# A change to a kernel

A Trainium2 kernel in Tile. Each change is traced through the code before it is run; then its result is given, and at the end why.

## The inputs

From the reference program:

~~~python
D_MODEL = 1024
BATCH = 1
SEQ = 256
DEPTH = 2
N_MIXERS = 2
HEAD_DIM = 64
FOX_HEADS = D_MODEL // HEAD_DIM
DIL_HEADS = D_MODEL // HEAD_DIM
DIL_CONFIGS = ((128, 1), (512, 4), (2048, 16))
N_DIL_GROUPS = len(DIL_CONFIGS)
ROPE_THETA = 500000.0
ROPE_DIM = HEAD_DIM // 4
D_FF = 2816
Q_BLOCK = 128
EPS = 1e-6
MACARON_WEIGHT = 0.5
N_SUBLAYERS = 3
N_FOX_LAYERS = (DEPTH + 1) // 2
N_DIL_LAYERS = DEPTH // 2
FOX_IN = 3 * FOX_HEADS * HEAD_DIM + FOX_HEADS
DIL_IN = N_DIL_GROUPS * 3 * DIL_HEADS * HEAD_DIM
kernel_name = "hybrid_fox_dilated_macaron_adaln"
_drawn_inputs = setup_inputs
def setup_inputs(seed: int = 0) -> dict:
    key = jax.random.key(seed)
    ks = jax.random.split(key, 20)
    D = D_MODEL
    nrm = jax.random.normal
    x = nrm(ks[0], (BATCH, SEQ, D), jnp.float32)
    c = nrm(ks[1], (BATCH, D), jnp.float32)
    offs = jax.random.randint(ks[2], (BATCH, 1), 0, 4096, dtype=jnp.int32)
    positions = (offs + jnp.arange(SEQ, dtype=jnp.int32)[None, :]).astype(jnp.int32)
    mod_w = nrm(ks[3], (DEPTH, D, N_SUBLAYERS * 3 * D), jnp.float32) * (0.5 * D ** -0.5)
    mod_b = nrm(ks[4], (DEPTH, N_SUBLAYERS * 3 * D), jnp.float32) * 0.01
    norm_g = 1.0 + 0.02 * nrm(ks[5], (DEPTH, N_SUBLAYERS, D), jnp.float32)
    ffn_w_gate = nrm(ks[6], (DEPTH, 2, D, D_FF), jnp.float32) * D ** -0.5
    ffn_w_up = nrm(ks[7], (DEPTH, 2, D, D_FF), jnp.float32) * D ** -0.5
    ffn_w_down = nrm(ks[8], (DEPTH, 2, D_FF, D), jnp.float32) * D_FF ** -0.5
    fox_w_in = nrm(ks[9], (N_FOX_LAYERS, D, FOX_IN), jnp.float32) * D ** -0.5
    fox_b_f = jax.random.uniform(ks[10], (N_FOX_LAYERS, FOX_HEADS), jnp.float32, 1.0, 6.0)
    fox_q_g = 1.0 + 0.02 * nrm(ks[11], (N_FOX_LAYERS, HEAD_DIM), jnp.float32)
    fox_k_g = 1.0 + 0.02 * nrm(ks[12], (N_FOX_LAYERS, HEAD_DIM), jnp.float32)
    fox_w_out = nrm(ks[13], (N_FOX_LAYERS, FOX_HEADS * HEAD_DIM, D), jnp.float32) * (FOX_HEADS * HEAD_DIM) ** -0.5
    dil_w_in = nrm(ks[14], (N_DIL_LAYERS, D, DIL_IN), jnp.float32) * D ** -0.5
    dil_q_g = 1.0 + 0.02 * nrm(ks[15], (N_DIL_LAYERS, N_DIL_GROUPS, HEAD_DIM), jnp.float32)
    dil_k_g = 1.0 + 0.02 * nrm(ks[16], (N_DIL_LAYERS, N_DIL_GROUPS, HEAD_DIM), jnp.float32)
    dil_w_out = nrm(ks[17], (N_DIL_LAYERS, DIL_HEADS * HEAD_DIM, D), jnp.float32) * (DIL_HEADS * HEAD_DIM) ** -0.5
    return {"x": x, "c": c, "positions": positions, "mod_w": mod_w, "mod_b": mod_b,
            "norm_g": norm_g, "ffn_w_gate": ffn_w_gate, "ffn_w_up": ffn_w_up,
            "ffn_w_down": ffn_w_down, "fox_w_in": fox_w_in, "fox_b_f": fox_b_f,
            "fox_q_g": fox_q_g, "fox_k_g": fox_k_g, "fox_w_out": fox_w_out,
            "dil_w_in": dil_w_in, "dil_q_g": dil_q_g, "dil_k_g": dil_k_g, "dil_w_out": dil_w_out}
def setup_inputs(seed=0):
    import zlib
    import numpy as np
    out = dict(_drawn_inputs(seed))
    spreads = {}
    factors = {'mod_b': 5.295,
     'norm_g': 8.0,
     'fox_q_g': 8.0,
     'fox_k_g': 8.0,
     'dil_q_g': 8.0,
     'dil_k_g': 8.0}
    for name, (base, spread) in spreads.items():
        noise = np.random.default_rng([zlib.crc32(name.encode()), seed]).standard_normal(out[name].shape)
        drawn = base * np.exp(spread * noise) if base else spread * noise
        out[name] = __import__('jax').numpy.asarray(drawn.astype(out[name].dtype))
    for name, factor in factors.items():
        out[name] = (out[name] * factor).astype(out[name].dtype)
    return out
~~~

## The kernel

This version passes the check below. Parts that the changes do not touch are left out, as marked.

~~~python
import heapq
from collections import deque
from contextlib import ExitStack
import concourse.bass as bass
import concourse.tile as tile
from concourse import mybir
from concourse._compat import with_exitstack
F32 = mybir.dt.float32
F32R = mybir.dt.float32r
I32 = mybir.dt.int32
BF16 = mybir.dt.bfloat16
AF = mybir.ActivationFunctionType
OP = mybir.AluOpType
AX = mybir.AxisListType
P = 128
D = 1024
S = 256
NT = S // P
KT = D // P
DFF = 2816
NF = DFF // P
H = 16
HD = 64
HG = 4
ROPE = 8
lo8, hi8 = slice(0, ROPE), slice(ROPE, 2 * ROPE)
OPEN_PE = 0
OPEN_GROUPS = (2, 2, 2, 2)
# ... lines 29 to 36 stand in the diff
DIL_PV = 14
WBUFS = 7
LAG = 4
FIRST = 4
TURN1 = 3
PUMP_FFN = 50
PUMP_FOX = 32
# ... lines 44 to 50 stand in the diff
RI_DELAY = 1
SLACK = 50000.0
AT_LEAST = 2
BEHIND = 2
SLIP = 1000.0
REL = 1
QUIET0 = 5
QUIET1 = 0
QUIETM = 8
HEAD_GAP = 2
MODS_A = ((0, 0, 2), (0, 1, 0), (0, 1, 1))
MODS_FOX = ((0, 1, 2), (0, 2, 0), (0, 2, 1))
MODS_B = ((0, 2, 2), (1, 0, 0), (1, 0, 1))
MODS_B2 = ((1, 0, 2), (1, 1, 0), (1, 1, 1))
# ... lines 65 to 70 stand in the diff
EPS = 1e-6
NEG = -1.0e30
BIG = 3.0e38
MAGIC = 12582912.0
INV_FREQ = ("0x1.0000000000000p+0", "0x1.8d275e0000000p-3", "0x1.3411900000000p-5", "0x1.ddee9c0000000p-8",
            "0x1.72ba440000000p-10", "0x1.1f91f00000000p-12", "0x1.be21880000000p-15", "0x1.5a0f4e0000000p-17")
INV_2PI = (0.1591796875, -2.4743378162384033e-05, -1.0300027497578412e-09)
TWO_PI = 6.283185307179586
PI_IN = 3.1415925
@with_exitstack
def trunk_kernel(ctx, tc, x_in, c_in, positions, mod_w, mod_b, norm_g, w_gate, w_up, w_down,
                 fox_w_in, fox_b_f, fox_q_g, fox_k_g, fox_w_out,
                 dil_w_in, dil_q_g, dil_k_g, dil_w_out, out, n_sub=6):
    nc = tc.nc
    const = ctx.enter_context(tc.tile_pool(name="const", bufs=1))
    main = ctx.enter_context(tc.tile_pool(name="main", bufs=1))
    rawp = ctx.enter_context(tc.tile_pool(name="raw", bufs=1))
    wp = ctx.enter_context(tc.tile_pool(name="wp", bufs=WBUFS))
    dp = ctx.enter_context(tc.tile_pool(name="dp", bufs=1, space=bass.MemoryType.DRAM))
    ps = ctx.enter_context(tc.tile_pool(name="ps", bufs=1, space=bass.MemoryType.PSUM))
    engines = mybir.EngineType
    ctx.enter_context(tc.manual_schedule(engines={engines.PE, engines.SP}))
    def in_order(on=True):
        return tc.manual_schedule(engines={engines.DVE, engines.Activation, engines.Pool}) if on else ExitStack()
    clock = {"pe": 0.0, "dve": 0.0, "act": 0.0}
    def size(ap):
        n = 1
        for d in ap.shape[1:]:
            n *= d
        return n
    def pe_cost(name, out, ins):
        if name == "transpose":
            return size(out) * 0.86
        return size(out) / 2.4 * (4 if ins[0].dtype == F32 else 1) + 5
    class Timed:
        def __init__(self, key, engine, cost):
            self.key, self.engine, self.cost = key, engine, cost
        def __getattr__(self, name):
            fn = getattr(self.engine, name)
            def run(*args, **kw):
                out = args[0] if args else kw["out"]
                if self.key != "pe":
                    clock[self.key] = max(clock[self.key], clock["pe"] - SLIP)
                clock[self.key] += self.cost(name, out, args[1:])
                return fn(*args, **kw)
            return run
    pe = Timed("pe", nc.tensor, pe_cost)
    dve = Timed("dve", nc.vector, lambda name, out, ins: size(out) * 1.045 + 65)
    act = Timed("act", nc.scalar, lambda name, out, ins: size(out) * 0.92 + 30)
    def late(key):
        return clock[key] > clock["pe"] + SLACK
    def bank():
        return ps.tile([P, 512], F32, tag="bank", bufs=8, name="bank")
    def bank4():
        return ps.tile([P, 4, P], F32, tag="bank", bufs=8, name="bank4")
    now = [0]
    events = []
    def at(delay, fn, mod=False):
        heapq.heappush(events, (now[0] + delay, seq(), fn, mod))
# ... lines 130 to 138 left out
    def spread_out(delay, steps):
        def run():
            try:
                next(steps)
                at(2, run)
            except StopIteration:
                pass
        at(delay, run)
    def dram(t, off, ap):
        return bass.AP(tensor=t.tensor, offset=t.offset + off, ap=ap)
    ident = const.tile([P, P], F32, name="ident")
    nc.gpsimd.memset(ident, 0.0)
    nc.gpsimd.affine_select(out=ident, in_=ident, compare_op=OP.not_equal, fill=1.0, base=0,
                            pattern=[[-1, P]], channel_multiplier=1)
    ones = const.tile([P, P], F32R, name="ones")
    nc.gpsimd.memset(ones.bitcast(F32), 1.0)
    mhalf = const.tile([P, 8], F32, name="mhalf")
# ... lines 156 to 161 left out
    ccols = const.tile([P, 1, KT], F32, name="ccols")
    gbcol = const.tile([P, 3, KT], F32, name="gbcol")
    ccol, (g00, shift_b, scale_b) = ccols[:, 0, :], (gbcol[:, i, :] for i in range(3))
    quiet = [0, 0]
    class Weights:
# ... lines 167 to 182 left out
        def split_hi(self):
# ... lines 184 to 186 left out
            act.copy(wh, self.raws[self.hi])
# ... lines 188 to 211 left out
        def release(self):
            def run():
                self.live -= 1
            at(REL, run)
    weights = Weights()
    mods = {}
    class Mods:
        def __init__(self, order):
            self.steps = [(v, k) for v in order for k in range(KT)]
            self.loaded, self.done, self.open = 0, 0, 0
# ... lines 222 to 229 left out
        def bias(self, step):
            if step < len(self.steps):
                l, s, j = self.steps[step][0]
                col = (s * 3 + j) * D
                nc.sync.dma_start(self.bias_tile[0:1, :], mod_b[l:l + 1, col:col + D])
        def load(self):
            if self.loaded < len(self.steps):
                (l, s, j), k = self.steps[self.loaded]
# ... lines 238 to 242 left out
        def run(self):
            v, k = self.steps[self.done]
# ... lines 245 to 250 left out
            dve.scalar_tensor_tensor(acc, raw, ccol[:, k:k + 1], self.bias_tile if k == 0 else acc,
                                           op0=OP.mult, op1=OP.add)
            self.done += 1
            self.load()
            if k == 0:
                self.bias(self.done - 1 + KT)
# ... lines 257 to 263 left out
        def finish(self, v, acc):
            def hi():
                if weights.live >= WBUFS:
                    return at(1, hi)
# ... lines 268 to 270 left out
                act.copy(ah, acc)
                at(1, lambda: lo(ah, al))
            def lo(ah, al):
                dve.tensor_sub(al, acc, ah.bitcast(F32))
                for h in range(2):
                    sl = slice(h * 512, (h + 1) * 512)
                    at(MOD_DELAY, lambda sl=sl, h=h: spread(sl, ah[:, sl], al[:, sl], h))
            def spread(sl, ah, al, h):
                dst = mods[v]
                bp = bank()
                pe.matmul(bp, ones, ah, start=True, stop=False)
                pe.matmul(bp, ones, al, start=False, stop=True)
                if v[2] == 1:
                    dve.scalar_tensor_tensor(dst[:, sl], bp, 1.0, dst[:, sl], op0=OP.add, op1=OP.mult)
                elif v[2] == 2 and v[1] != 1:
                    act.activation(dst[:, sl], bp, AF.Copy, scale=0.5)
                else:
                    act.copy(dst[:, sl], bp)
# ... lines 289 to 291 left out
            at(1, hi)
    class Pump:
        def __init__(self, vectors, units):
            self.n, self.units, self.done, self.seen = len(vectors) * KT, units, 0, 0
# ... lines 296 to 298 left out
        def go(self, want, force=False):
            if self.done < want and now[0] >= quiet[1] and (
                    force or self.done < want - BEHIND or not late("dve")):
                if vectors.open and vectors.steps[vectors.done][1] == 0:
                    return
                vectors.run()
                self.done += 1
        def flush(self):
            while self.done < self.n or vectors.open:
# ... lines 308 to 310 left out
    def mm3(o, ah, al, wh, wl, first, last):
        pe.matmul(o, ah, wh, start=first, stop=False)
        pe.matmul(o, ah, wl, start=False, stop=False)
        pe.matmul(o, al, wh, start=False, stop=last)
# ... lines 315 to 318 left out
    def rms_scale(ss):
        ms = main.tile([P, 1], F32, tag="msq", bufs=4, name="msq")
        dve.scalar_tensor_tensor(ms, ss[:, 0:1], EPS, ss[:, 1:2], op0=OP.add, op1=OP.add)
# ... lines 322 to 324 left out
    class Boundary:
        def __init__(self, t, ys, l, s):
            self.t, self.ys, self.gate = t, ys, mods[l, s, 2]
            self.next = (l, s + 1) if s < 2 else (l + 1, 0)
            self.last = self.next[0] * 3 + self.next[1] >= n_sub
            self.ss = main.tile([P, 2], F32, tag="ss", bufs=4, name="ss")
            self.g, self.u = {}, {}
        def half(self, h):
            return slice(h * 512, (h + 1) * 512)
# ... lines 334 to 336 left out
        def add(self, h):
            t, sl = self.t, self.half(h)
            dve.tensor_add(x[t][:, sl], x[t][:, sl], self.g[h])
            if self.last:
# ... lines 341 to 344 left out
        def gain(self, h):
            if not self.last:
                self.u[h] = main.tile([P, 512], F32, tag="u", bufs=3, name="u")
                dve.tensor_mul(self.u[h], x[self.t][:, self.half(h)], mods[self.next + (1,)][:, self.half(h)])
        def root(self):
            if not self.last:
                self.rs = rms_scale(self.ss)
        def scale(self, h):
            if not self.last:
                dve.scalar_tensor_tensor(self.u[h], self.u[h], self.rs, mods[self.next + (0,)][:, self.half(h)],
                                               op0=OP.mult, op1=OP.add)
        def turn(self, h, low=True):
            if self.last:
                return
            t, tp, ks = self.t, bank4(), slice(h * 4, (h + 1) * 4)
            for k in range(4):
                pe.transpose(tp[:, k, :], self.u[h][:, k * P:(k + 1) * P], ident)
            act.copy(hTh[t][:, ks, :], tp)
            self.low = lambda: dve.tensor_sub(hTl[t][:, ks, :], tp, hTh[t][:, ks, :].bitcast(F32))
            if low:
                self.low()
# ... lines 366 to 385 left out
    def out_phase(n_k, ah, al, l, s, pump, ready=None):
        ys = [[bank() for _ in range(2)] for _ in range(NT)]
        def products(k, w, t, halves=(0, 1)):
            while ready is not None and (k, t) not in ready:
                tick()
            for h in halves:
                sl = slice(h * 512, (h + 1) * 512)
# ... lines 393 to 408 left out
        b0.add(0)
        b0.gain(0)
# ... lines 411 to 413 left out
        b0.add(1)
        b0.gain(1)
# ... lines 416 to 418 left out
        at(3, lambda: b0.turn(0, False))
        at(4, lambda: b0.turn(1, False))
        at(2, lambda: b1.gated(0))
        at(3, lambda: b1.add(0))
        at(3, lambda: b0.last or b0.low())
# ... lines 424 to 427 left out
        b1.add(1)
        b1.gain(0)
        b1.root()
        b0.last or b0.low()
        b1.gain(1)
        b1.scale(0)
        b1.scale(1)
        at(TURN1, lambda: b1.turn(0))
        at(TURN1 + 1, lambda: b1.turn(1))
# ... lines 437 to 448 left out
    def ffn(l, i, s, pool, n_first, new_mods, permute=False, opening=None):
# ... lines 450 to 452 left out
        def proj(lead=0):
            o = [bank() for _ in range(NT)]
# ... lines 455 to 464 left out
        def evacuate(dh, dl, src):
            act.copy(dh, src)
            dve.tensor_sub(dl, src, dh.bitcast(F32))
        def combine(t, c0, n, sg, up):
            dve.tensor_mul(sg[:, 0:n], sg[:, 0:n], up)
            def turn():
                nb = n // P
                tp = bank4()
                for b in range(nb):
                    pe.transpose(tp[:, b, :], sg[:, b * P:(b + 1) * P], ident)
                ks = slice(c0 // P, c0 // P + nb)
                if permute:
                    half = P // NT
                    src = tp[:, 0:nb, :].rearrange("p b (j r) -> p r b j", r=NT)
                    dh, dl = (a[:, :, ks, t * half:(t + 1) * half] for a in (aTh, aTl))
                else:
                    src = tp[:, 0:nb, :]
                    dh, dl = (a[:, t, ks, :] for a in (aTh, aTl))
                evacuate(dh, dl, src)
            at(ACT_DELAY + t, turn)
# ... lines 485 to 503 left out
    def open_trunk(wg, wu, pool):
# ... lines 505 to 515 left out
        def columns(rows, n, cols):
            cps = bank()
            pe.transpose(cps[:, 0:n * KT], rows, ident[0:n * KT, 0:n * KT])
            dve.tensor_copy(cols.rearrange("p a k -> p (a k)"), cps[:, 0:n * KT])
        columns(c8, 1, ccols)
        xT = pool.tile([P, NT, KT, P], F32, name="xT")
        outs = [[bank() for _ in range(NT)] for _ in range(3)]
# ... lines 523 to 528 left out
        def normalize(t):
# ... lines 530 to 533 left out
            def half(h):
# ... lines 535 to 537 left out
                for k in range(4):
                    pe.transpose(tp[:, k, :], xn[:, k * P:(k + 1) * P], ident)
                act.copy(xT[:, t, h * 4:(h + 1) * 4, :], tp)
# ... lines 541 to 549 left out
        def load_weights(q):
            k0, n = groups[q]
            for k in range(k0, k0 + n):
                rows = slice(k * P, (k + 1) * P)
# ... lines 554 to 561 left out
        def split(key):
# ... lines 563 to 565 left out
            act.copy(wh, raw)
# ... lines 567 to 571 left out
        def reduce(q, rows, extra=()):
            n = groups[q][1]
            for k in rows:
# ... lines 575 to 577 left out
                else:
                    dve.scalar_tensor_tensor(accs[q, k % 2], raws[q, k], ccol[:, k:k + 1], accs[q, k % 2],
                                                   op0=OP.mult, op1=OP.add)
                if extra:
                    extra.pop(0)()
        def modulate(q, between):
            k0, n = groups[q]
            cp = bank()
            terms = [(raws[q, k], ccol[:, k:k + 1]) for k in range(KT - OPEN_PE, KT)]
            terms += [(accs[q, i], ones.bitcast(F32)[:, 0:1]) for i in range(2)]
            for j in range(2):
                for i in range(n):
                    for m, (a, c) in enumerate(terms):
                        pe.matmul(cp[:, n * j + i:n * j + i + 1], a[:, j, i * P:(i + 1) * P], c,
                                         start=m == 0, stop=m == len(terms) - 1)
            between()
            ks = slice(k0, k0 + n)
            sb = pool.tile([P, 2, 2], F32, tag="sb", bufs=4, name="sb")
            dve.scalar_tensor_tensor(sb[:, 1, 0:n], cp[:, n:2 * n], 1.0, scale_b[:, ks], op0=OP.add, op1=OP.add)
            dve.tensor_mul(sb[:, 1, 0:n], sb[:, 1, 0:n], g00[:, ks])
            dve.tensor_add(sb[:, 0, 0:n], cp[:, 0:n], shift_b[:, ks])
            hk = pool.tile([P, NT, 2, P], F32, tag="hk", bufs=2, name="hk")
            for i in range(n):
                dve.tensor_scalar(hk[:, :, i, :], xT[:, :, k0 + i], sb[:, 1, i:i + 1], sb[:, 0, i:i + 1],
                                        op0=OP.mult, op1=OP.add)
            for t in range(NT):
                opened[0] = act.copy(hTh[t][:, ks, :], hk[:, t, 0:n])
# ... lines 605 to 622 left out
                if not uses[key]:
                    weights.release()
            tick()
        def keys(q):
            k0, n = groups[q]
            return [kw for k in range(k0, k0 + n) for kw in ([(0, k), (1, k)] if k % 2 == 0 else [(0, k)])]
        nq = len(groups)
        head, rest = range(0, OPEN_HEAD), range(OPEN_HEAD, KT - OPEN_PE)
        load_mod(0, range(KT))
        load_weights(0)
        halves = normalize(0) + normalize(1)
        reduce(0, range(KT - OPEN_PE), halves)
        columns(gb8, 3, gbcol)
        backlog = []
        for q in range(nq):
            todo = keys(q)
            if q:
                load_weights(q)
                reduce(q, rest)
            def between():
                split(todo.pop(0))
            modulate(q, between)
            while todo:
                split(todo.pop(0))
            if q + 1 < nq:
                load_mod(q + 1, range(KT))
                reduce(q + 1, head)
            else:
                weights.start()
            for piece in backlog:
                products(piece)
            todo = pieces(q)
            cut = len(todo) if q == nq - 1 else max(0, len(todo) - OPEN_HOLD)
            for piece in todo[:cut]:
                products(piece)
            backlog = todo[cut:]
        return outs
    def causal(ap, nblk, base):
        nc.gpsimd.affine_select(out=ap, in_=ap, compare_op=OP.is_ge, fill=NEG, base=base,
                                pattern=[[-1, nblk * P]], channel_multiplier=1)
    def head_norm(o, pool, then):
        sq = pool.tile([P, 8, HD], F32, tag="sq", bufs=1, name="sq")
        act.activation(sq.rearrange("p a b -> p (a b)"), o, AF.Square, scale=0.125)
        ms = pool.tile([P, 8], F32, tag="hms", bufs=3, name="hms")
        dve.tensor_reduce(ms, sq, axis=AX.X, op=OP.add)
        nc.gpsimd.tensor_scalar(ms, ms, EPS, None, op0=OP.add)
        rs = pool.tile([P, 8], F32, tag="hrs", bufs=3, name="hrs")
        nc.gpsimd.tensor_tensor(rs, ms, mhalf, op=OP.pow)
        def scale():
            qn = pool.tile([P, 8, HD], F32, tag="qn", bufs=2, name="qn")
            dve.tensor_tensor(qn, o.rearrange("p (a b) -> p a b", b=HD),
                                    rs[:, :, None].to_broadcast([P, 8, HD]), op=OP.mult)
            then(qn)
        at(HEAD_GAP, scale)
    def head_transpose(qn, qT, kT, t, gain):
        tp = bank4()
        for b in range(4):
            pe.transpose(tp[:, b, :], qn[:, 2 * b:2 * b + 2, :].rearrange("p a b -> p (a b)"), ident)
# ... lines 681 to 687 stand in the diff
        pts = {}
        def scores(i, t):
            n, m = mask(t)
            lg = bank()
            logits(i, t, lg)
            lo = pool.tile([P, 512], F32, tag="lo", bufs=LO_BUFS, name="lo")
            nm = pool.tile([P, 1], F32, tag="nm", bufs=4, name="nm")
            dve.tensor_tensor_reduce(out=lo[:, 0:n], in0=lg[:, 0:n], in1=m, scale=-1.0, scalar=BIG,
                                           op0=OP.add, op1=OP.min, accum_out=nm)
            act.activation(lo[:, 0:n], lo[:, 0:n], AF.Exp, bias=nm, scale=-1.0,
                                 accum_out=sums[:, t, i:i + 1])
            pts[i, t] = lo
        def turn(i, t):
            n, _ = mask(t)
            nb = n // P
            lo = pts[i, t]
            tp = bank4()
            for b in range(nb):
                pe.transpose(tp[:, b, :], lo[:, b * P:(b + 1) * P], ident)
            pt = pool.tile([P, 4, P], F32, tag="pt", bufs=4, name="pt")
            act.copy(pt[:, 0:nb, :], tp[:, 0:nb, :])
            pts[i, t] = pt
        def values(i, t):
            if ob[0] is None:
                ob[0] = ps.tile([P, HG // 2, NT, P], F32, tag="bank", bufs=8, name="obank")
            o = ob[0][(i % 2) * HD:(i % 2 + 1) * HD, i // 2, t, :]
            vb = vblk(i, t)
            for b, v in enumerate(vb):
                pe.matmul(o, v, pts[i, t][:, b, :], start=b == 0, stop=b == len(vb) - 1)
        def close():
            ri = pool.tile([P, NT, HG], F32, tag="ri", bufs=2, name="ri")
            dve.reciprocal(ri, sums)
            wide = pool.tile([P, NT, HG, HD], F32, tag="on", bufs=2, name="wide")
            act.copy(wide, ri[:, :, :, None].to_broadcast([P, NT, HG, HD]))
            at(RI_DELAY, lambda: normalize(wide))
        def normalize(wide):
            rb = ps.tile([P, HG // 2, NT, P], F32, tag="bank", bufs=8, name="rbank")
            for pair in range(HG // 2):
                for t in range(NT):
                    cols = wide[:, t, 2 * pair:2 * pair + 2, :].rearrange("p a b -> p (a b)")
                    pe.matmul(rb[:, pair, t, :], cols, ident, start=True, stop=True)
            on = pool.tile([P, HG // 2, NT, P], F32, tag="on", bufs=2, name="on")
            act.copy(on, rb)
            dve.tensor_mul(on, ob[0], on)
            ks = slice(2 * g, 2 * g + 2)
            for t in range(NT):
                act.copy(oTh[t][:, ks, :], on[:, :, t, :])
                dve.tensor_sub(oTl[t][:, ks, :], on[:, :, t, :], oTh[t][:, ks, :].bitcast(F32))
                done.update(((2 * g, t), (2 * g + 1, t)))
# ... lines 737 to 745 stand in the diff
            for c0, n in cols:
                r.append((raw[:, :, c:c + n], w[u * kk * P:(u + 1) * kk * P, c0:c0 + n].rearrange("(k p) n -> p k n", p=P)))
                c += n
            return r
        for u in range(KT // kk):
            weights.plan.append(([kk, sum(n for _, n in cols)], lambda raw, u=u: loads(raw, u)))
    def in_proj(width, kk, pump, n_first=0):
        o = [bank() for _ in range(NT)]
        def products(u, wt, t):
            for i in range(kk):
                k = u * kk + i
                mm3(o[t][:, 0:width], hTh[t][:, k, :], hTl[t][:, k, :], wt[0][:, i, :], wt[1][:, i, :],
                    k == 0, k == KT - 1)
        two_tiles(KT // kk, n_first, products, pump)
        return o
    def fox_tables():
        masks = []
        for t in range(NT):
            m = const.tile([P, (t + 1) * P], F32, name=f"fmask{t}")
            nc.gpsimd.memset(m, 0.0)
            causal(m, t + 1, t * P)
            masks.append(m)
        tri = const.tile([P, P], F32, name="tri")
        nc.gpsimd.memset(tri, -1.0)
        nc.gpsimd.affine_select(out=tri, in_=tri, compare_op=OP.is_ge, fill=0.0, base=0,
# ... lines 771 to 778 stand in the diff
                nc.sync.dma_start(gcol[r * HD:(r + 1) * HD, i:i + 1], gsrc.rearrange("o d -> d o"))
        bf = const.tile([P, NT, H], F32, name="bf")
        for t in range(NT):
            nc.sync.dma_start(bf[:, t, :], dram(fox_b_f, 0, [[0, P], [1, H]]))
        yield
        gain = const.tile([P, 1], F32, name="fgain")
        dve.scalar_tensor_tensor(gain, gcol[:, 0:1], HD ** -0.5, gcol[:, 1:2], op0=OP.mult, op1=OP.mult)
        tabs["fox"] = masks, tri, neg1, idr, gain, bf
    def plan_fox():
        w = fox_w_in[0]
        for kind, g in FOX_ORDER:
            if kind == "v":
                plan_in(w, [(2 * D + g * GW, GW)] + ([(3 * D, H)] if g == 0 else []), 2 if g == 0 else 4)
            else:
                plan_in(w, [(g * GW, GW), (D + g * GW, GW)], 2)
        plan_out(KT, fox_w_out[0])
    def fox(l, pool, n_first):
        pump = Pump(MODS_FOX, PUMP_FOX)
        masks, tri, neg1, idr, gain, bf = tabs["fox"]
# ... lines 798 to 806 stand in the diff
                dve.tensor_add(z[:, t, :], v[t][:, GW:GW + H], bf[:, t, :])
            e = pool.tile([P, NT, H], F32, name="fe")
            dve.scalar_tensor_tensor(e, z, -1.0, z, op0=OP.mult, op1=OP.max)
            act.activation(e, e, AF.Exp, scale=-1.0)
            u = pool.tile([P, NT, H], F32, name="fu")
            ln = pool.tile([P, NT, H], F32, name="fln")
            d = pool.tile([P, NT, H], F32, name="fd")
            ru = pool.tile([P, NT, H], F32, name="fru")
            def log():
                dve.tensor_scalar(u, e, 1.0, None, op0=OP.add)
                act.activation(ln, u, AF.Ln)
                dve.scalar_tensor_tensor(d, u, -1.0, e, op0=OP.add, op1=OP.subtract)
                dve.reciprocal(ru, u)
# ... lines 820 to 845 stand in the diff
        qkT = {}
        def do_v(g):
            lead = n_first if g == 0 else 0
            vp = in_proj(GW + (H if g == 0 else 0), 2 if g == 0 else 4, pump, lead)
            v = [pool.tile([P, GW], F32, tag=f"v{t}", bufs=3, name=f"v{t}") for t in range(NT)]
            for t in range(NT):
                act.copy(v[t], vp[t][:, 0:GW])
            if g == 0:
                forget(vp)
                at(CUM_DELAY, cumulate)
            vt[g] = v
        def do_qk(g):
            qk = in_proj(2 * GW, 2, pump)
            qT = pool.tile([P, 2, S], F32, tag="qT", bufs=2, name="qT")
# ... lines 860 to 881 stand in the diff
        def tiny(name, dt=F32):
            return pool.tile([P, NT, n8], dt, name=name)
        pi = pool.tile([P, NT], I32, name="posi")
        for t in range(NT):
            nc.sync.dma_start(pi[:, t:t + 1], positions[0].rearrange("(j r o) -> r j o", r=NT, o=1)[t])
        yield
        pf = pool.tile([P, NT], F32, name="posf")
        dve.tensor_copy(pf, pi)
        inv = pool.tile([P, n8], F32, name="inv")
        for j in range(n8):
            nc.gpsimd.memset(inv[:, j:j + 1], float.fromhex(INV_FREQ[j]))
        ang = tiny("ang")
        dve.tensor_tensor(ang, pf[:, :, None].to_broadcast([P, NT, n8]),
                                inv[:, None, :].to_broadcast([P, NT, n8]), op=OP.mult)
        ah = tiny("angh", F32R)
        dve.tensor_copy(ah, ang)
        al = tiny("angl")
        dve.tensor_sub(al, ang, ah.bitcast(F32))
        rnd = tiny("rnd")
        def wrap(v):
            dve.tensor_scalar(rnd, v, MAGIC, None, op0=OP.add)
            dve.tensor_scalar(rnd, rnd, MAGIC, None, op0=OP.subtract)
            dve.tensor_sub(v, v, rnd)
            yield
        turns = tiny("turns")
        term = tiny("term")
        first = True
        for cst in reversed(INV_2PI):
            for part in (al, ah.bitcast(F32)):
                o = turns if first else term
                dve.tensor_scalar(o, part, cst, None, op0=OP.mult)
                yield from wrap(o)
                if not first:
                    dve.tensor_add(turns, turns, term)
                    yield from wrap(turns)
                first = False
        res = []
        for name, shift in (("cos", 0.25), ("sin", 0.0)):
            a = tiny(name)
            dve.tensor_scalar(a, turns, shift, None, op0=OP.add)
            yield from wrap(a)
            dve.tensor_scalar(a, a, TWO_PI, PI_IN, op0=OP.mult, op1=OP.min)
            dve.tensor_scalar(a, a, -PI_IN, None, op0=OP.max)
            act.activation(a, a, AF.Sin)
            res.append(a)
            yield
        return res
    def dil_tables():
        pool = const
        gb = main.tile([P, 2, ND, HD], F32, tag="gy", bufs=2, name="gb")
        gcol = pool.tile([P, 2, ND], F32, name="gcol")
        for i, gsrc in enumerate((dil_q_g, dil_k_g)):
            nc.sync.dma_start(gb[:, i], dram(gsrc, 0, [[0, P], [HD, ND], [1, HD]]))
            for r in range(2):
                nc.sync.dma_start(gcol[r * HD:(r + 1) * HD, i, :], gsrc[0].rearrange("g d -> d g"))
        cos, sin = yield from rope_tables(pool, const)
        gain = pool.tile([P, ND], F32, name="gain")
        dve.scalar_tensor_tensor(gain, gcol[:, 0], HD ** -0.5, gcol[:, 1], op0=OP.mult, op1=OP.mult)
        for r in range(2):
            dve.memset(gain[r * HD:r * HD + 2 * ROPE, :], HD ** -0.5)
        ctab = pool.tile([P, NT, ND, 2, 2 * ROPE], F32, name="ctab")
        stab = pool.tile([P, NT, ND, 2, 2 * ROPE], F32, name="stab")
        for t in range(NT):
            for i in range(2):
                cb = cos[:, t, None, :].to_broadcast([P, ND, ROPE])
                sb = sin[:, t, None, :].to_broadcast([P, ND, ROPE])
# ... lines 948 to 955 left out
        for b in range(2, 4):
            its[b] = main.tile([P, P], I32, tag="junk", bufs=2, name="mi")
            nc.gpsimd.iota(its[b], pattern=[[-1, P]], base=P, channel_multiplier=1)
# ... lines 959 to 966 left out
        for t in range(NT):
            m = masks[t]
            for b in range(4):
                window = DIL[max(b - 1, 0)][0]
                off = t - b if b < 2 else 0
                if b < 2:
                    nc.gpsimd.memset(m[:, b, :], 0.0)
                nc.gpsimd.affine_select(out=m[:, b, :], in_=m[:, b, :], compare_op=OP.is_ge, fill=NEG, base=off,
                                        pattern=[[-NT, P]], channel_multiplier=NT)
                if window < S:
                    nc.gpsimd.affine_select(out=m[:, b, :], in_=m[:, b, :], compare_op=OP.is_ge, fill=NEG,
                                            base=window - off, pattern=[[NT, P]], channel_multiplier=-NT)
        tabs["dil"] = masks, ctab, stab, gain
    def plan_dil():
        w = dil_w_in[0]
        def col(g, i, hg):
            return (g * 3 + i) * D + hg * GW
        for hg in range(NG):
            for g in range(ND):
                plan_in(w, [(col(g, 0, hg), GW), (col(g, 1, hg), GW)], 2)
            plan_in(w, [(col(0, 2, hg), GW), (col(1, 2, hg), GW)], 2)
            plan_in(w, [(col(2, 2, hg), GW)], 4)
        plan_out(KT, dil_w_out[0])
    def dilated(l, pool, n_first):
        pump = Pump(MODS_DIL, PUMP_DIL)
        masks, ctab, stab, gain = tabs["dil"]
        done = set()
        oTh = [pool.tile([P, KT, P], F32R, tag=f"oTh{t}", name=f"oTh{t}") for t in range(NT)]
        oTl = [pool.tile([P, KT, P], F32R, tag=f"oTl{t}", name=f"oTl{t}") for t in range(NT)]
        def rope(qn, t, g):
            q4 = qn.rearrange("p (i h) d -> p i h d", i=2)
            a = pool.tile([P, 2, HG, 2 * ROPE], F32, tag="ra", bufs=2, name="ra")
            b = pool.tile([P, 2, HG, 2 * ROPE], F32, tag="rb", bufs=2, name="rb")
            def tab(tb, sl, n):
                return tb[:, t, g, :, None, sl].to_broadcast([P, 2, HG, n])
            both = slice(0, 2 * ROPE)
            dve.tensor_tensor(a, q4[:, :, :, both], tab(ctab, both, 2 * ROPE), op=OP.mult)
            dve.tensor_tensor(b[:, :, :, lo8], q4[:, :, :, hi8], tab(stab, lo8, ROPE), op=OP.mult)
            dve.tensor_tensor(b[:, :, :, hi8], q4[:, :, :, lo8], tab(stab, hi8, ROPE), op=OP.mult)
            dve.tensor_tensor(q4[:, :, :, both], a, b, op=OP.add)
        def heads(qTs, kTs, vs):
            def logits(i, t, lg):
                lo_p, pair = (i % 2) * HD, i // 2
                c = 0
                for g in range(ND):
                    keys = slice(0, S) if g == 0 else slice(t * P, (t + 1) * P)
                    n = keys.stop - keys.start
                    pe.matmul(lg[:, c:c + n], qTs[g][lo_p:lo_p + HD, pair, t * P:(t + 1) * P],
                                     kTs[g][lo_p:lo_p + HD, pair, keys], start=True, stop=True)
                    c += n
            def vblk(i, t):
                hs = slice(i * HD, (i + 1) * HD)
                return [vs[0][0][:, hs], vs[1][0][:, hs], vs[t][1][:, hs], vs[t][2][:, hs]]
            return logits, lambda t: (4 * P, masks[t].rearrange("p b n -> p (b n)")), vblk
        for hg in range(NG):
            last = hg == NG - 1
            qTs, kTs = [], []
            for g in range(ND):
                qk = in_proj(2 * GW, 2, pump, n_first if hg == 0 and g == 0 else 0)
                qT = pool.tile([P, 2, S], F32, tag=f"qT{g}", bufs=1, name=f"qT{g}")
                kT = pool.tile([P, 2, S], F32, tag=f"kT{g}", bufs=1, name=f"kT{g}")
# ... lines 1028 to 1040 stand in the diff
                act.copy(v.rearrange("p g n -> p (g n)"), vp[t])
                vs[t] += [v[:, 0, :], v[:, 1, :]]
            vp = in_proj(GW, 4, pump)
            for t in range(NT):
                v = pool.tile([P, GW], F32, tag=f"w{t}", bufs=1, name=f"w{t}")
                act.copy(v, vp[t][:, 0:GW])
                vs[t].append(v)
        out_phase(KT, lambda t, k: oTh[t][:, k, :], lambda t, k: oTl[t][:, k, :], l, 1, pump, done)
    def permute_tokens():
        half = P // NT
        spill = dp.tile([S, D], F32, name="spill")
        for t in range(NT):
            nc.sync.dma_start(spill[t * P:(t + 1) * P, :], x[t])
        def reload():
            for r in range(NT):
                x[r] = main.tile([P, D], F32, tag=f"x{r}", name=f"xp{r}")
                nc.sync.dma_start(x[r], spill.rearrange("(j r) d -> r j d", r=NT)[r])
        at(4, reload)
    tabs = {}
    plan_ffn(0, 0, 3)
    plan_fox()
    plan_ffn(0, 1, 0)
    plan_ffn(1, 0, 0)
    plan_dil()
    plan_ffn(1, 1, 0)
    with tc.tile_pool(name="open", bufs=1) as op, in_order():
        opening = open_trunk(w_gate[0, 0], w_up[0, 0], op)
    with tc.tile_pool(name="ffnA", bufs=1) as fp, in_order(MAN & 1):
        vectors.start()
        spread_out(12, fox_tables())
        ffn(0, 0, 0, fp, 0, MODS_A, opening=opening)
    if n_sub == 1:
        return
    with tc.tile_pool(name="fox", bufs=1) as ap, in_order(MAN & 4):
        fox(0, ap, FIRST)
    if n_sub == 2:
        return
    with tc.tile_pool(name="ffnB", bufs=1) as fp, in_order(MAN & 2):
        at(20, permute_tokens)
        ffn(0, 1, 2, fp, FIRST, MODS_B, permute=True)
        if n_sub == 3:
            return
        spread_out(12, dil_tables())
        ffn(1, 0, 0, fp, FIRST, MODS_B2)
    if n_sub == 4:
        return
    with tc.tile_pool(name="dil", bufs=1) as ap, in_order(MAN & 8):
        dilated(1, ap, FIRST)
    if n_sub == 5:
        return
    with tc.tile_pool(name="ffnC", bufs=1) as fp, in_order(MAN & 2):
        ffn(1, 1, 2, fp, FIRST, MODS_C)
_INS = ['x', 'c', 'positions', 'mod_w', 'mod_b', 'norm_g', 'ffn_w_gate', 'ffn_w_up', 'ffn_w_down',
        'fox_w_in', 'fox_b_f', 'fox_q_g', 'fox_k_g', 'fox_w_out',
        'dil_w_in', 'dil_q_g', 'dil_k_g', 'dil_w_out']
_OUTS = [((1, S, D), 'float32')]
def build(inputs, **kw):
    import numpy as _np
    import concourse.bacc as _bacc
    nc = _bacc.Bacc("TRN2", target_bir_lowering=False, num_devices=1)
    arrays, args = {}, []
    for name in _INS:
        a = _np.ascontiguousarray(inputs[name])
        arrays[f"in_{name}_dram"] = a
        args.append(nc.dram_tensor(f"in_{name}_dram", a.shape, mybir.dt.from_np(a.dtype), kind="ExternalInput").ap())
    for i, (shape, dtype) in enumerate(_OUTS):
        dt = mybir.dt.from_np(_np.dtype(dtype))
        args.append(nc.dram_tensor(f"out_{i}_dram", shape, dt, kind="ExternalOutput").ap())
# ... lines 1109 to 1116 left out
~~~

## The check

Each version is built for the chip and then run in the instruction-level simulator with its race detector on. The run must end, and the outputs must be finite and agree with the reference within bounds. A version can fail by a data race, a semaphore race, a deadlock, NaN or inf, wrong values, a read of memory that it has not written, or a refusal by the build. The simulator fills memory that was never written with NaN and refuses most reads of bytes that still belong to an earlier tile. Tile gives a tile its slot at its first write; tiles of one tag take their slots in the order in which the code first writes them, while other ready work may be reordered; a deadlock over slots is found when the kernel is built. The race detector takes semaphore waits and drains, with what follows from them, as order. Queue order serves between TensorE's matmuls and transposes, except in the row-tile case below; on another engine it does not order a compute instruction's write after an earlier compute instruction's read, whatever the distance. It also counts as data races, when nothing orders them, two engines on one PSUM bank and 32-partition quadrant, reads included; two matmuls from different row tiles of one tiling mode into one bank and quadrant; and two Pool instructions in which different Q7 cores both read or both write the same 16 partitions, the cores being counted from each operand's start partition. A wait on an engine's compute instruction covers its earlier compute instructions. Most reads of SBUF or PSUM bytes last written under another tensor's name are refused, padding included.

## Change 1, to the kernel above

~~~diff
--- before.py
+++ after.py
@@ -29,8 +29,12 @@
 OPEN_HEAD = 4
 OPEN_HOLD = 2
 LO_BUFS = 2
-T_DELAY = 3
-PV_DELAY = 2
+T_FOX = 3
+T_DIL = 3
+PV_FOX = 2
+PV_DIL = 2
+FOX_FIRST = (6, 7, 7, 7)
+FOX_PV = (0, 0, 14, 0)
 CUM_DELAY = 8
 FOX_ORDER = (("v", 0), ("qk", 0), ("qk", 1), ("v", 1), ("qk", 2), ("qk", 3), ("v", 2), ("v", 3))
 DIL_FIRST = 8
@@ -44,7 +48,8 @@
 PUMP_DIL = 70
 MOD_DELAY = 4
 ACT_DELAY = 3
-NORM_DELAY = 5
+NORM_FOX = 5
+NORM_DIL = 6
 RAWS = 4
 AHEAD = 6
 MAN = 0
@@ -65,6 +70,7 @@
 MODS_DIL = ((1, 1, 2), (1, 2, 0), (1, 2, 1))
 MODS_C = ((1, 2, 2),)
 NG = H // HG
+CUM = 3 * H
 GW = HG * HD
 DIL = ((128, 1), (512, 4), (2048, 16))
 ND = len(DIL)
@@ -681,7 +687,7 @@
         tok = slice(t * P, (t + 1) * P)
         dve.tensor_scalar(qT[:, :, tok], tp[:, 0:2, :], gain, None, op0=OP.mult)
         act.copy(kT[:, :, tok], tp[:, 2:4, :])
-    def attention(g, first, gap, pv_first, logits, mask, vblk, oTh, oTl, done, pool):
+    def attention(g, first, gap, delays, pv_first, logits, mask, vblk, oTh, oTl, done, pool):
         steps = [(i, t) for i in range(HG) for t in range(NT)]
         ob = [None] * NT
         sums = pool.tile([P, NT, HG], F32, tag="sums", bufs=2, name="sums")
@@ -737,9 +743,9 @@
         for s, (i, t) in enumerate(steps):
             base = first + s * gap
             at(base, lambda i=i, t=t: scores(i, t))
-            at(base + T_DELAY, lambda i=i, t=t: turn(i, t))
-            at(max(pv_first + s * gap, base + T_DELAY + PV_DELAY), lambda i=i, t=t: values(i, t))
-        at(max(pv_first, first + T_DELAY + PV_DELAY) + (len(steps) - 1) * gap, close)
+            at(base + delays[0], lambda i=i, t=t: turn(i, t))
+            at(max(pv_first + s * gap, base + sum(delays)), lambda i=i, t=t: values(i, t))
+        at(max(pv_first, first + sum(delays)) + (len(steps) - 1) * gap, close)
     def plan_in(w, cols, kk):
         def loads(raw, u):
             r, c = [], 0
@@ -771,8 +777,10 @@
                                 pattern=[[1, P]], channel_multiplier=-1)
         neg1 = const.tile([P, P], F32, name="neg1")
         nc.gpsimd.memset(neg1, -1.0)
-        idr = const.tile([H, H], F32R, name="idr")
-        dve.tensor_copy(idr, ident[0:H, 0:H])
+        idr = const.tile([CUM, H], F32R, name="idr")
+        nc.gpsimd.memset(idr.bitcast(F32), 0.0)
+        for r in (0, 2 * H):
+            dve.tensor_copy(idr[r:r + H, :], ident[r:r + H, r:r + H])
         gcol = const.tile([P, 2], F32, name="fgcol")
         for i, gsrc in enumerate((fox_q_g, fox_k_g)):
             for r in range(2):
@@ -798,9 +806,9 @@
         done = set()
         oTh = [pool.tile([P, KT, P], F32R, tag=f"oTh{t}", name=f"oTh{t}") for t in range(NT)]
         oTl = [pool.tile([P, KT, P], F32R, tag=f"oTl{t}", name=f"oTl{t}") for t in range(NT)]
-        fl = pool.tile([P, NT, H], F32, name="fl")
-        nch = pool.tile([H, S], F32R, name="nch")
-        ncl = pool.tile([H, S], F32R, name="ncl")
+        fl = pool.tile([P, NT, CUM], F32, name="fl")
+        nc.gpsimd.memset(fl, 0.0)
+        ncum = pool.tile([CUM, S], F32R, name="ncum")
         def forget(v):
             z = pool.tile([P, NT, H], F32, name="fz")
             for t in range(NT):
@@ -820,26 +828,25 @@
                 dve.tensor_mul(d, d, ru)
             def close():
                 dve.tensor_sub(ln, d, ln)
-                dve.scalar_tensor_tensor(fl, z, 0.0, ln, op0=OP.min, op1=OP.add)
+                for r in (0, 2 * H):
+                    dve.scalar_tensor_tensor(fl[:, :, r:r + H], z, 0.0, ln, op0=OP.min, op1=OP.add)
             at(2, log)
             at(4, close)
         def cumulate():
             for t in range(NT):
                 cols = slice(t * P, (t + 1) * P)
-                cp = bank()[0:H, 0:P]
+                cp = bank()[0:CUM, 0:P]
                 for b in range(t + 1):
                     pe.matmul(cp, fl[:, b, :], tri if b == t else neg1, start=b == 0, stop=b == t)
-                act.copy(nch[:, cols], cp)
-                dve.tensor_sub(ncl[:, cols], cp, nch[:, cols].bitcast(F32))
+                act.copy(ncum[:, cols], cp)
+                dve.tensor_sub(ncum[2 * H:CUM, cols], cp[2 * H:CUM, :], ncum[2 * H:CUM, cols].bitcast(F32))
         def heads(g, qT, kT):
             def logits(i, t, lg):
                 h = g * HG + i
                 lo_p, pair, n = (i % 2) * HD, i // 2, (t + 1) * P
+                pe.matmul(lg[:, 0:S], idr[:, h:h + 1].to_broadcast([CUM, P]), ncum, start=True, stop=False)
                 pe.matmul(lg[:, 0:n], qT[lo_p:lo_p + HD, pair, t * P:(t + 1) * P],
-                                 kT[lo_p:lo_p + HD, pair, 0:n], start=True, stop=False)
-                row = idr[:, h:h + 1].to_broadcast([H, P])
-                pe.matmul(lg[:, 0:n], row, nch[:, 0:n], start=False, stop=False)
-                pe.matmul(lg[:, 0:n], row, ncl[:, 0:n], start=False, stop=True)
+                          kT[lo_p:lo_p + HD, pair, 0:n], start=False, stop=True)
             return (logits, lambda t: ((t + 1) * P, masks[t]),
                     lambda i, t: [vt[g][b][:, i * HD:(i + 1) * HD] for b in range(t + 1)])
         vt = {}
@@ -860,22 +867,16 @@
             kT = pool.tile([P, 2, S], F32, tag="kT", bufs=2, name="kT")
             for t in range(NT):
                 head_norm(qk[t], pool, lambda qn, t=t: at(
-                    NORM_DELAY + t - HEAD_GAP, lambda: head_transpose(qn, qT, kT, t, gain)))
+                    NORM_FOX + t - HEAD_GAP, lambda: head_transpose(qn, qT, kT, t, gain)))
             qkT[g] = qT, kT
-        def do_heads(g, first, pv_first=0):
-            attention(g, first, 1, pv_first, *heads(g, *qkT[g]), oTh, oTl, done, pool)
-        do_v(0)
-        do_qk(0)
-        do_heads(0, 6)
-        do_qk(1)
-        do_heads(1, 7)
-        do_v(1)
-        do_qk(2)
-        do_heads(2, 7, 14)
-        do_qk(3)
-        do_heads(3, 7)
-        do_v(2)
-        do_v(3)
+        def do_heads(g):
+            attention(g, FOX_FIRST[g], 1, (T_FOX, PV_FOX), FOX_PV[g], *heads(g, *qkT[g]), oTh, oTl, done, pool)
+        for kind, g in FOX_ORDER:
+            if kind == "v":
+                do_v(g)
+            else:
+                do_qk(g)
+                do_heads(g)
         out_phase(KT, lambda t, k: oTh[t][:, k, :], lambda t, k: oTl[t][:, k, :], l, 1, pump, done)
     def rope_tables(pool, cpool):
         n8 = ROPE
@@ -1028,13 +1029,13 @@
                 for t in range(NT):
                     def then(qn, t=t, g=g, qT=qT, kT=kT):
                         rope(qn, t, g)
-                        at(NORM_DELAY + t + 1 - HEAD_GAP,
+                        at(NORM_DIL + t - HEAD_GAP,
                            lambda: head_transpose(qn, qT, kT, t, gain[:, g:g + 1]))
                     head_norm(qk[t], pool, then)
                 qTs.append(qT)
                 kTs.append(kT)
             vs = [[] for _ in range(NT)]
-            attention(hg, DIL_FIRST, 1 if last else 2, DIL_PV, *heads(qTs, kTs, vs), oTh, oTl, done, pool)
+            attention(hg, DIL_FIRST, 1 if last else 2, (T_DIL, PV_DIL), DIL_PV, *heads(qTs, kTs, vs), oTh, oTl, done, pool)
             vp = in_proj(2 * GW, 2, pump)
             for t in range(NT):
                 v = pool.tile([P, 2, GW], F32, tag=f"v{t}", bufs=1, name=f"v{t}")
~~~

### Trace

1. The diff, hunk by hunk.
- Constants: `T_DELAY`, `PV_DELAY` split into FOX and DIL copies (3, 2); `FOX_FIRST = (6, 7, 7, 7)`, `FOX_PV = (0, 0, 14, 0)`.
- `NORM_DELAY = 5` becomes `NORM_FOX = 5`, `NORM_DIL = 6`.
- `CUM = 3 * H` = 48.
- `attention` gains a `delays` argument, used for `turn`, `values`, `close`.
- `idr` grows from [16, 16] to [48, 16] F32R, zeroed on GpSimd, then filled by two VectorE copies from `ident`.
- `fl` grows to [128, 2, 48] with a GpSimd memset; `nch`, `ncl` merge into `ncum` [48, 256] F32R.
- `close` in `forget` writes `fl` twice, columns 0:16 and 32:48.
- `cumulate`: `cp` is partitions 0:48 of a `bank` tile; one copy over 48 partitions, one in-place subtract on 32:48.
- `logits`: one K=48 matmul with `start=True` over 256 columns, then the K=64 q·k matmul with `start=False`.
- The `do_v`/`do_qk`/`do_heads` list becomes a loop over `FOX_ORDER`.
- The dilated `head_transpose` delay and `attention` call use the new names.

2. Do the delays move? `sum(delays)` = 3 + 2 = 5 = old `T_DELAY + PV_DELAY`; `delays[0]` = 3. Dilated: old 5 + t + 1 − 2 = t + 4, new 6 + t − 2 = t + 4. The loop yields v0, qk0, heads0(6), qk1, heads1(7), v1, qk2, heads2(7, 14), qk3, heads3(7), v2, v3, the old list call for call. Every event keeps its tick.

3. `idr` contents. `for r in (0, 2 * H): dve.tensor_copy(idr[r:r + H, :], ident[r:r + H, r:r + H])`. r = 0: partitions 0:16 get `ident[0:16, 0:16]`. r = 32: partitions 32:48 get `ident[32:48, 32:48]`, a 16×16 identity. Input and output start on the same partition, 0 or 32. Partitions 16:32 keep the zeros of `nc.gpsimd.memset(idr.bitcast(F32), 0.0)`, a view of the same tile. Column h has 1.0 at rows h and 32 + h. Tile places the wait between the Pool memset and the VectorE copies. All 48 × 16 elements are written before `logits` reads them.

4. `fl`. `nc.gpsimd.memset(fl, 0.0)` covers all 2 × 48 columns in SBUF, legal for GpSimd. No other Pool instruction touches `fl`; the Pool ops of `head_norm` work on `hms`, `hrs`, `mhalf`. `close` writes min(z, 0) + ln to `fl[:, :, 0:16]` and `fl[:, :, 32:48]`; `z` and `ln` are [128, 2, 16] and are only read. Columns 16:32 stay 0. `at(4, close)` precedes `at(CUM_DELAY, cumulate)` at 8, so the matmuls are traced after the writes.

5. `cumulate` by hand. t = 0: `pe.matmul(cp, fl[:, 0, :], tri, start=True, stop=True)`, K = 128, M = 48, N = 128. t = 1, a fresh `bank()`: b = 0 with `neg1`, start; b = 1 with `tri`, stop. Output partitions 0:16 and 32:48 hold the same sums, 16:32 hold zeros. Both matmuls write both quadrants 0 and 1, and `start` clears both. `act.copy(ncum[:, cols], cp)` writes 48 partitions, rounded to F32R (hi). `dve.tensor_sub(ncum[32:48, cols], cp[32:48, :], ncum[32:48, cols].bitcast(F32))` reads hi and leaves cp − hi (lo) in place; one PSUM input, one SBUF input, both from partition 32. It depends on the ScalarE copy through `ncum`, which also keeps the two engines apart on the bank. Row h + row 32 + h = hi + lo, the sum formerly made by `nch` and `ncl`.

6. Is all of `ncum` written when t = 0 now reads 256 columns? `cumulate` writes both halves in one call, so the question is only whether it was traced before the first `logits`. The old `logits` read `nch[:, 0:128]`, written in that same call. `at(CUM_DELAY, ...)` is set in `do_v(0)`, and `scores` of heads0 comes 6 ticks after the end of `do_qk(0)`'s projection; step 2 shows those ticks unchanged. Columns 128:256 are therefore written under the name `ncum` before the read.

7. Accumulation in `lg`. The first matmul has `start=True` on `lg[:, 0:256]`, M = 128. The Trainium skill, "PSUM — Partial Sum Buffer", says such a matmul clears the bank's bits on the written quadrants and sets them on the columns it writes. The q·k matmul over `lg[:, 0:n]`, n = 128 or 256, finds bits set and adds. For t = 0, columns 128:256 hold only the forget term and `scores` reads `lg[:, 0:n]`. The sum equals the old one in another order. Whether the builder minds a group whose matmuls differ in width is not decided by the printed lines.

8. Row tiles into one bank. q·k operands: `qT[lo_p:lo_p + HD, ...]`, K = 64, `lo_p = (i % 2) * HD`: rows 0:64 for i = 0, 2 and rows 64:128 for i = 1, 3. The forget matmul: `idr[:, h:h + 1].to_broadcast([CUM, P])` and `ncum`, K = 48, always from partition 0. The Trainium skill, "TensorE: Matmul & The Clock Gate", says the array is addressed in 32-row strips, the row tile following the operands' start partition. K = 48 spans two strips, as K = 64 does: the same 64-row, 128-column tiling. The old K = 16 matmuls filled one strip, a 32-row mode, different from the q·k mode, so the old pair did not meet the rule on "one tiling mode". The rounding of 48 to a 64-row tile is inferred from the strips; the builder's lines for it are not printed.
- i = 0, t = 0: both matmuls on row tile 0; queue order serves.
- i = 0, t = 1: the same, another bank.
- i = 1, t = 0, h = 1: forget matmul on row tile 0, q·k on row tile 64, both writing all four quadrants of the bank of `lg`, columns 0:128 in common.
- i = 3 and every later group g repeat this.

9. Does anything order that pair? The two matmuls are adjacent in `logits`, with no other engine's instruction between them on `lg`. Tile gives two TensorE instructions queue order only, and `manual_schedule` on PE fixes issue order, not completion. A wait of the q·k matmul on `qT`/`kT` is a wait on VectorE and ScalarE work from an earlier transpose, which does not follow from this forget matmul. The PSUM page already cited states that different row tiles cannot use one bank at once and that software must synchronise them. The pair at i = 1 is unordered.

10. Remaining places. `fl` adds 256 bytes per partition, `ncum` replaces two 1 KiB tiles with one, and `bank` counts are unchanged: no space or slot question. The dilated `logits` uses one `lo_p` per bank. F32R operands are paired with F32R as before.

11. Weighing. Values, initialisation and timing check out in steps 2 to 7. The fault that remains is in steps 8 and 9: two 64-row matmuls from row tiles 0 and 64 into one bank for odd heads, with queue order only, present on every schedule and first met at g = 0, i = 1, t = 0. A build refusal over step 7 is possible but unsupported by printed lines. The forecast is a data race on the `lg` bank.

Verdict before the run: it fails with a data race (chance of passing: 17 in 100).

### Result

The version failed with a data race.

~~~text
PsumBankConflict: PSUM bank conflict (core 0): PE WRITE(bank_2305) and the earlier PE WRITE(bank_2305) both use PSUM bank 5, partitions 0-31, and nothing orders them: the earlier instruction is PE instruction #1074 and engine PE is only synchronized with PE instructions through #1059. PSUM collision: two Tensor Engine matmuls from different row tiles (stationary operands at SBUF partitions 0 and 64, tiling mode 64x128) write the same PSUM bank quadrant (partitions 0-127 and 0-127) without ordering. The PE array runs different row tiles of one tiling mode concurrently; on trn2 this is NRT error 1004 (PSUM_COLLISION) at 4 or more fp32 columns per matmul and silently wrong sums at 1-2 columns.
Prior Instruction I-2306 :  PE Matmult out=[dt.float32@bank_2305_set:[[512, 128], [1, 256]]] in=[dt.float32r@ncum_1934_set:[[256, 48], [1, 256]], dt.float32r@idr_789_set+1:[[16, 48], [0, 128]]] start_tensor_calc=True stop_tensor_calc=False tile_size=(64, 128) tile_position=(0, 0) 
Current Instruction I-2307 :  PE Matmult out=[dt.float32@bank_2305_set:[[512, 128], [1, 128]]] in=[dt.float32@kT_2167_set+32768:[[512, 64], [1, 128]], dt.float32@qT_2166_set+32768:[[512, 64], [1, 128]]] start_tensor_calc=False stop_tensor_calc=True tile_size=(64, 128) tile_position=(64, 0) 
~~~

## Trying a fix

Steps 8 and 9: I-2306 reads `idr`/`ncum` at `tile_position=(0, 0)`, I-2307 reads `kT`/`qT` at `(64, 0)`, both `tile_size=(64, 128)` on `bank_2305`. The contraction must leave the 64-row mode: `CUM = 5 * H`, with the low part at row 64, serves every head.

~~~diff
--- before.py
+++ after.py
@@ -71,5 +71,5 @@
 MODS_C = ((1, 2, 2),)
 NG = H // HG
-CUM = 3 * H
+CUM = 5 * H
 GW = HG * HD
 DIL = ((128, 1), (512, 4), (2048, 16))
@@ -780,5 +780,5 @@
         idr = const.tile([CUM, H], F32R, name="idr")
         nc.gpsimd.memset(idr.bitcast(F32), 0.0)
-        for r in (0, 2 * H):
+        for r in (0, 4 * H):
             dve.tensor_copy(idr[r:r + H, :], ident[r:r + H, r:r + H])
         gcol = const.tile([P, 2], F32, name="fgcol")
@@ -829,5 +829,5 @@
             def close():
                 dve.tensor_sub(ln, d, ln)
-                for r in (0, 2 * H):
+                for r in (0, 4 * H):
                     dve.scalar_tensor_tensor(fl[:, :, r:r + H], z, 0.0, ln, op0=OP.min, op1=OP.add)
             at(2, log)
@@ -840,5 +840,5 @@
                     pe.matmul(cp, fl[:, b, :], tri if b == t else neg1, start=b == 0, stop=b == t)
                 act.copy(ncum[:, cols], cp)
-                dve.tensor_sub(ncum[2 * H:CUM, cols], cp[2 * H:CUM, :], ncum[2 * H:CUM, cols].bitcast(F32))
+                dve.tensor_sub(ncum[4 * H:CUM, cols], cp[4 * H:CUM, :], ncum[4 * H:CUM, cols].bitcast(F32))
         def heads(g, qT, kT):
             def logits(i, t, lg):
~~~

K = 80 no longer fits 64 rows, so the forget matmul should take a 128-row tile, a mode other than that of q·k; the kernel before the change also mixed modes in `lg`. Rows 16:64 of `idr` and `ncum` hold zeros, and 64:80 holds the low part. `fl` grows to 640 bytes per partition, still below the old total with `nch` and `ncl`. The mixed widths of step 7 remain the main risk. Chance of passing: 88 in 100.

The patched version passed the check.

The pass confirms the repair, though it was not run on a chip; no run prints the 128-row tile inferred for K = 80. The patch cures the fault and keeps the single forget matmul, giving up nothing but 256 more bytes of `fl` per partition. "The contraction must leave the 64-row mode" is too strong: operands starting on each head's own `lo_p` row would also remove the pair. That the earlier kernel "also mixed modes" is inferred. That a chip keeps matmuls of two modes apart is taken from the rule's words "of one tiling mode". The mixed widths were no longer a risk for the build: the race was reported from a kernel that had been built with them.

## Why change 1 failed

The deciding rule is in the message and in the Trainium skill, "PSUM — Partial Sum Buffer", which agree: different row tiles of one tiling mode must not write one bank and quadrant unordered. Before the change, the `nch`/`ncl` matmuls had K = 16, likely a 32-row mode beside the 64-row q·k.

The fault is not only the simulator's: that page reports error 1004 from 4 fp32 columns per matmul, and these write 256 and 128.

The trace in hindsight. The forecast was right. Steps 8 and 9 decided it, naming the reported pair: g = 0, i = 1, t = 0, row tiles 0 and 64. Step 4's words that `ln` is only read hold for the two writes of `fl`; `close` itself first writes `ln` with `dve.tensor_sub(ln, d, ln)`. The result confirms step 8's inferred rounding of 48 rows to a 64-row tile. It closes step 7's doubt: the build accepted a group of widths 256 and 128, which the patched version keeps. Step 8's 32-row mode for the old K = 16 matmuls remains an inference. Step 2's "Every event keeps its tick" is shown only for the delays in the diff: `late`, which `Pump.go` asks, reads clocks that the change moves, and the code of `tick` is left out. Step 6 rested on that. Step 9's reading of `manual_schedule` was a guess that the verdict did not need.

To carry over. When a change alters the contraction size or the operands' start partition of a matmul that shares a PSUM bank with another, round each K up to its row-tile size and compare the operands' start partitions for every head. The same tiling mode with different start rows, writing one bank and quadrant with only queue order between them, is a bank collision.
